# Sharing the residual additions of the two per-layer-embedding stages between the vector engine and gpsimd

A Trainium2 kernel in raw Bass, reviewed for correctness before it was run.

## The reference

~~~python
import jax, jax.numpy as jnp
from jax import lax
import numpy as np
import math
D_MODEL = 1024
BATCH = 1
SEQ = 256
DEPTH = 2
PLE_DIM = 256
N_MIXERS = 2
D_FF = 2816
FFN_HALF = 0.5
MLA_HEADS = 16
MLA_Q_RANK = 512
MLA_KV_RANK = 256
MLA_NOPE = 64
MLA_ROPE = 32
MLA_V = 64
ROPE_THETA = 10000.0
FOX_HEADS = 16
FOX_HEAD_DIM = 64
Q_BLOCK = 128
EPS = 1e-6
N_MLA_LAYERS = (DEPTH + N_MIXERS - 1) // N_MIXERS
N_FOX_LAYERS = DEPTH // N_MIXERS
def rms_norm(x, g):
    xf = x.astype(jnp.float32)
    y = xf * lax.rsqrt(jnp.mean(xf * xf, axis=-1, keepdims=True) + EPS)
    return (y * g.astype(jnp.float32)).astype(x.dtype)
def swiglu(x, w_in, w_out):
    gate, up = jnp.split(x @ w_in, 2, axis=-1)
    return (jax.nn.silu(gate) * up) @ w_out
def rope(x, pos):
    r = x.shape[-1]
    inv_freq = ROPE_THETA ** (-jnp.arange(0, r, 2, dtype=jnp.float32) / r)
    ang = pos.astype(jnp.float32)[:, :, None, None] * inv_freq
    cos = jnp.cos(ang).astype(x.dtype)
    sin = jnp.sin(ang).astype(x.dtype)
    x1, x2 = jnp.split(x, 2, axis=-1)
    return jnp.concatenate([x1 * cos - x2 * sin, x1 * sin + x2 * cos], axis=-1)
def block_causal_attention(q, k, v, decay=None):
    b, s, h, dk = q.shape
    dv = v.shape[-1]
    nb = s // Q_BLOCK
    scale = dk ** -0.5
    qb = q.reshape(b, nb, Q_BLOCK, h, dk).transpose(1, 0, 2, 3, 4)
    blk = jnp.arange(nb)
    k_pos = jnp.arange(s)
    c_k = None if decay is None else decay.transpose(0, 2, 1)
    def attend(qi, i, c_qi):
        logits = jnp.einsum('bqhd,bkhd->bhqk', qi, k).astype(jnp.float32) * scale
        if c_qi is not None:
            logits = logits + c_qi[:, :, :, None] - c_k[:, :, None, :]
        q_pos = i * Q_BLOCK + jnp.arange(Q_BLOCK)
        mask = k_pos[None, :] <= q_pos[:, None]
        logits = jnp.where(mask[None, None], logits, -jnp.inf)
        probs = jax.nn.softmax(logits, axis=-1)
        return jnp.einsum('bhqk,bkhd->bqhd', probs.astype(v.dtype), v)
    if decay is None:
        out = lax.map(lambda a: attend(a[0], a[1], None), (qb, blk))
    else:
        c_qb = decay.reshape(b, nb, Q_BLOCK, h).transpose(1, 0, 3, 2)
        out = lax.map(lambda a: attend(a[0], a[1], a[2]), (qb, blk, c_qb))
    return out.transpose(1, 0, 2, 3, 4).reshape(b, s, h, dv)
def mla_mixer(hn, pos, w_in, g_q_lat, w_uq, g_kv_lat, w_ukv, g_qn, g_kn, w_o):
    b, s, _ = hn.shape
    z = hn @ w_in
    c_q = z[..., :MLA_Q_RANK]
    c_kv = z[..., MLA_Q_RANK:MLA_Q_RANK + MLA_KV_RANK]
    k_pe = z[..., MLA_Q_RANK + MLA_KV_RANK:]
    q = (rms_norm(c_q, g_q_lat) @ w_uq).reshape(b, s, MLA_HEADS, MLA_NOPE + MLA_ROPE)
    kv = (rms_norm(c_kv, g_kv_lat) @ w_ukv).reshape(b, s, MLA_HEADS, MLA_NOPE + MLA_V)
    k_nope, v = kv[..., :MLA_NOPE], kv[..., MLA_NOPE:]
    k_pe_h = jnp.broadcast_to(k_pe[:, :, None, :], (b, s, MLA_HEADS, MLA_ROPE))
    k = jnp.concatenate([k_nope, k_pe_h], axis=-1)
    q = rms_norm(q, g_qn)
    k = rms_norm(k, g_kn)
    q = jnp.concatenate([q[..., :MLA_NOPE], rope(q[..., MLA_NOPE:], pos)], axis=-1)
    k = jnp.concatenate([k[..., :MLA_NOPE], rope(k[..., MLA_NOPE:], pos)], axis=-1)
    o = block_causal_attention(q, k, v)
    return o.reshape(b, s, MLA_HEADS * MLA_V) @ w_o
def fox_mixer(hn, w_in, b_f, g_qn, g_kn, w_o):
    b, s, _ = hn.shape
    hd = FOX_HEADS * FOX_HEAD_DIM
    z = hn @ w_in
    q = z[..., :hd].reshape(b, s, FOX_HEADS, FOX_HEAD_DIM)
    k = z[..., hd:2 * hd].reshape(b, s, FOX_HEADS, FOX_HEAD_DIM)
    v = z[..., 2 * hd:3 * hd].reshape(b, s, FOX_HEADS, FOX_HEAD_DIM)
    f_logit = z[..., 3 * hd:].astype(jnp.float32) + b_f.astype(jnp.float32)
    log_f = jax.nn.log_sigmoid(f_logit)
    decay = jnp.cumsum(log_f, axis=1)
    q = rms_norm(q, g_qn)
    k = rms_norm(k, g_kn)
    o = block_causal_attention(q, k, v, decay)
    return o.reshape(b, s, hd) @ w_o
def first_inputs(seed: int = 0) -> dict:
    key = jax.random.key(seed)
    ks = iter(jax.random.split(key, 40))
    def dense(shape, fan_in):
        return jax.random.normal(next(ks), shape, jnp.float32) * (fan_in ** -0.5)
    def gain(shape):
        return 1.0 + 0.1 * jax.random.normal(next(ks), shape, jnp.float32)
    x = jax.random.normal(next(ks), (BATCH, SEQ, D_MODEL), jnp.float32)
    p = jax.random.normal(next(ks), (DEPTH, BATCH, SEQ, PLE_DIM), jnp.float32)
    positions = jnp.broadcast_to(jnp.arange(SEQ, dtype=jnp.int32), (BATCH, SEQ))
    na, nf = N_MLA_LAYERS, N_FOX_LAYERS
    fox_in = 3 * FOX_HEADS * FOX_HEAD_DIM + FOX_HEADS
    return {
        "x": x,
        "p": p,
        "positions": positions,
        "g_ffn1": gain((DEPTH, D_MODEL)),
        "g_mix": gain((DEPTH, D_MODEL)),
        "g_ffn2": gain((DEPTH, D_MODEL)),
        "g_ple": gain((DEPTH, D_MODEL)),
        "ffn1_w_in": dense((DEPTH, D_MODEL, 2 * D_FF), D_MODEL),
        "ffn1_w_out": dense((DEPTH, D_FF, D_MODEL), D_FF),
        "ffn2_w_in": dense((DEPTH, D_MODEL, 2 * D_FF), D_MODEL),
        "ffn2_w_out": dense((DEPTH, D_FF, D_MODEL), D_FF),
        "ple_w_proj": dense((DEPTH, PLE_DIM, D_MODEL), PLE_DIM),
        "ple_w_gate": dense((DEPTH, D_MODEL, D_MODEL), D_MODEL),
        "mla_w_in": dense((na, D_MODEL, MLA_Q_RANK + MLA_KV_RANK + MLA_ROPE), D_MODEL),
        "mla_g_q_lat": gain((na, MLA_Q_RANK)),
        "mla_w_uq": dense((na, MLA_Q_RANK, MLA_HEADS * (MLA_NOPE + MLA_ROPE)), MLA_Q_RANK),
        "mla_g_kv_lat": gain((na, MLA_KV_RANK)),
        "mla_w_ukv": dense((na, MLA_KV_RANK, MLA_HEADS * (MLA_NOPE + MLA_V)), MLA_KV_RANK),
        "mla_g_qn": gain((na, MLA_NOPE + MLA_ROPE)),
        "mla_g_kn": gain((na, MLA_NOPE + MLA_ROPE)),
        "mla_w_o": dense((na, MLA_HEADS * MLA_V, D_MODEL), MLA_HEADS * MLA_V),
        "fox_w_in": dense((nf, D_MODEL, fox_in), D_MODEL),
        "fox_b_f": jax.random.uniform(next(ks), (nf, FOX_HEADS), jnp.float32, 1.0, 4.0),
        "fox_g_qn": gain((nf, FOX_HEAD_DIM)),
        "fox_g_kn": gain((nf, FOX_HEAD_DIM)),
        "fox_w_o": dense((nf, FOX_HEADS * FOX_HEAD_DIM, D_MODEL), FOX_HEADS * FOX_HEAD_DIM),
    }
def first_block(x, p, positions, g_ffn1, g_mix, g_ffn2, g_ple,
              ffn1_w_in, ffn1_w_out, ffn2_w_in, ffn2_w_out, ple_w_proj, ple_w_gate,
              mla_w_in, mla_g_q_lat, mla_w_uq, mla_g_kv_lat, mla_w_ukv,
              mla_g_qn, mla_g_kn, mla_w_o,
              fox_w_in, fox_b_f, fox_g_qn, fox_g_kn, fox_w_o):
    h = x
    for i in range(DEPTH):
        h = h + FFN_HALF * swiglu(rms_norm(h, g_ffn1[i]), ffn1_w_in[i], ffn1_w_out[i])
        hn = rms_norm(h, g_mix[i])
        j = i // N_MIXERS
        if i % N_MIXERS == 0:
            h = h + mla_mixer(hn, positions, mla_w_in[j], mla_g_q_lat[j], mla_w_uq[j],
                              mla_g_kv_lat[j], mla_w_ukv[j], mla_g_qn[j], mla_g_kn[j],
                              mla_w_o[j])
        else:
            h = h + fox_mixer(hn, fox_w_in[j], fox_b_f[j], fox_g_qn[j], fox_g_kn[j],
                              fox_w_o[j])
        h = h + FFN_HALF * swiglu(rms_norm(h, g_ffn2[i]), ffn2_w_in[i], ffn2_w_out[i])
        gate = jax.nn.sigmoid(rms_norm(h, g_ple[i]) @ ple_w_gate[i])
        h = h + gate * (p[i] @ ple_w_proj[i])
    return h
DEPTH_2 = 1
BRANCH_W = D_MODEL // 2
POOL_WINDOWS = (2, 4, 8, 16)
N_POOL_GROUPS = len(POOL_WINDOWS)
POOL_GROUP_W = BRANCH_W // N_POOL_GROUPS
DILATED_GROUPS = ((128, 1), (512, 4), (2048, 16))
N_ATT_GROUPS = len(DILATED_GROUPS)
HEAD_DIM = 64
HEADS_PER_GROUP = BRANCH_W // HEAD_DIM
N_ATT_HEADS = N_ATT_GROUPS * HEADS_PER_GROUP
QKV_W = N_ATT_HEADS * HEAD_DIM
NUM_BUCKETS = 32
MAX_DISTANCE = 1024
IN_W = 2 * BRANCH_W + 3 * QKV_W + BRANCH_W + 2 * D_MODEL
RMS_EPS = 1e-6
NEG_INF = -1e30
def _rmsnorm(x, g):
    xf = x.astype(jnp.float32)
    r = lax.rsqrt(jnp.mean(xf * xf, axis=-1, keepdims=True) + RMS_EPS)
    return (xf * r).astype(x.dtype) * g
def _t5_bucket(rel):
    nb = NUM_BUCKETS // 2
    ret = (rel > 0).astype(jnp.int32) * nb
    n = jnp.abs(rel)
    max_exact = nb // 2
    nf = jnp.maximum(n, 1).astype(jnp.float32)
    large = max_exact + (jnp.log(nf / max_exact) / math.log(MAX_DISTANCE / max_exact)
                         * (nb - max_exact)).astype(jnp.int32)
    large = jnp.minimum(large, nb - 1)
    return ret + jnp.where(n < max_exact, n, large)
def _multiscale_pool(u, w_pool, pool_scale):
    B, S, _ = u.shape
    ug = u.reshape(B, S, N_POOL_GROUPS, POOL_GROUP_W)
    cs = jnp.cumsum(ug.astype(jnp.float32), axis=1)
    cs = jnp.concatenate([jnp.zeros_like(cs[:, :1]), cs], axis=1)
    pos = jnp.arange(S, dtype=jnp.int32)[:, None]
    half = jnp.array([w // 2 for w in POOL_WINDOWS], dtype=jnp.int32)[None, :]
    lo = jnp.maximum(pos - half, 0)
    hi = jnp.minimum(pos + half - 1, S - 1)
    gidx = jnp.arange(N_POOL_GROUPS, dtype=jnp.int32)[None, :]
    win_sum = cs[:, hi + 1, gidx] - cs[:, lo, gidx]
    count = (hi - lo + 1).astype(jnp.float32)[None, :, :, None]
    pooled = (win_sum / count).astype(u.dtype) - ug
    mixed = jnp.einsum('bsgc,gcd->bsgd', pooled, w_pool)
    return mixed.reshape(B, S, BRANCH_W) * pool_scale
def _dilated_attention(q, k, v, rel_bias):
    B, S = q.shape[0], q.shape[1]
    n_blocks = S // Q_BLOCK
    scale = 1.0 / math.sqrt(HEAD_DIM)
    cfg = []
    for g, (window, dil) in enumerate(DILATED_GROUPS):
        n_side = window // (2 * dil)
        offs = jnp.arange(-n_side, n_side + 1, dtype=jnp.int32) * dil
        bias = rel_bias[_t5_bucket(offs)][:, g * HEADS_PER_GROUP:(g + 1) * HEADS_PER_GROUP]
        cfg.append((offs, bias.T.astype(jnp.float32), k[:, :, g], v[:, :, g]))
    def block(i):
        s0 = i * Q_BLOCK
        qpos = s0 + jnp.arange(Q_BLOCK, dtype=jnp.int32)
        qb = lax.dynamic_slice_in_dim(q, s0, Q_BLOCK, axis=1).astype(jnp.float32) * scale
        lses, outs = [], []
        for g, (offs, bias, kg_all, vg_all) in enumerate(cfg):
            nk = offs.shape[0]
            kpos = qpos[:, None] + offs[None, :]
            valid = (kpos >= 0) & (kpos < S)
            kidx = jnp.clip(kpos, 0, S - 1).reshape(-1)
            kg = jnp.take(kg_all, kidx, axis=1).reshape(B, Q_BLOCK, nk, HEADS_PER_GROUP, HEAD_DIM)
            vg = jnp.take(vg_all, kidx, axis=1).reshape(B, Q_BLOCK, nk, HEADS_PER_GROUP, HEAD_DIM)
            s = jnp.einsum('bqhd,bqkhd->bhqk', qb[:, :, g], kg.astype(jnp.float32))
            s = s + bias[None, :, None, :]
            s = jnp.where(valid[None, None], s, NEG_INF)
            lse = jax.nn.logsumexp(s, axis=-1)
            p = jnp.exp(s - lse[..., None])
            outs.append(jnp.einsum('bhqk,bqkhd->bqhd', p, vg.astype(jnp.float32)))
            lses.append(lse)
        wts = jax.nn.softmax(jnp.stack(lses, axis=0), axis=0)
        wts = jnp.transpose(wts, (0, 1, 3, 2))[..., None]
        out = jnp.sum(wts * jnp.stack(outs, axis=0), axis=0)
        return out.astype(q.dtype)
    o = lax.map(block, jnp.arange(n_blocks, dtype=jnp.int32))
    o = jnp.transpose(o, (1, 0, 2, 3, 4))
    return o.reshape(B, S, HEADS_PER_GROUP * HEAD_DIM)
def second_inputs(seed: int = 0) -> dict:
    key = jax.random.key(seed)
    ks = jax.random.split(key, 12)
    f32 = jnp.float32
    x = jax.random.normal(ks[0], (BATCH, SEQ, D_MODEL), f32)
    norm_gain = 1.0 + 0.05 * jax.random.normal(ks[1], (DEPTH_2, D_MODEL), f32)
    w_in = jax.random.normal(ks[2], (DEPTH_2, D_MODEL, IN_W), f32) * D_MODEL ** -0.5
    b_gate = 0.01 * jax.random.normal(ks[3], (DEPTH_2, 2, D_MODEL), f32)
    rel_bias = 0.5 * jax.random.normal(ks[4], (NUM_BUCKETS, N_ATT_HEADS), f32)
    w_pool = jax.random.normal(ks[5], (DEPTH_2, N_POOL_GROUPS, POOL_GROUP_W, POOL_GROUP_W), f32) * POOL_GROUP_W ** -0.5
    pool_scale = 1.0 + 0.1 * jax.random.normal(ks[6], (DEPTH_2, BRANCH_W), f32)
    w_proj_a = jax.random.normal(ks[7], (DEPTH_2, BRANCH_W, D_MODEL), f32) * BRANCH_W ** -0.5
    w_proj_b = jax.random.normal(ks[8], (DEPTH_2, BRANCH_W, D_MODEL), f32) * BRANCH_W ** -0.5
    w_out = jax.random.normal(ks[9], (DEPTH_2, D_MODEL, D_MODEL), f32) * D_MODEL ** -0.5
    final_gain = 1.0 + 0.05 * jax.random.normal(ks[10], (D_MODEL,), f32)
    return {"x": x, "norm_gain": norm_gain, "w_in": w_in, "b_gate": b_gate,
            "rel_bias": rel_bias, "w_pool": w_pool, "pool_scale": pool_scale,
            "w_proj_a": w_proj_a, "w_proj_b": w_proj_b, "w_out": w_out,
            "final_gain": final_gain}
def second_block(x, norm_gain, w_in, b_gate, rel_bias, w_pool, pool_scale,
              w_proj_a, w_proj_b, w_out, final_gain):
    B, S, D = x.shape
    splits = np.cumsum([BRANCH_W, BRANCH_W, QKV_W, QKV_W, QKV_W, BRANCH_W]).tolist()
    for l in range(DEPTH_2):
        h = _rmsnorm(x, norm_gain[l])
        z = h @ w_in[l]
        a_in, a_gate, q, k, v, b_gp, g_logits = jnp.split(z, splits, axis=-1)
        y_a = (_multiscale_pool(a_in, w_pool[l], pool_scale[l]) * jax.nn.silu(a_gate)) @ w_proj_a[l]
        shp = (B, S, N_ATT_GROUPS, HEADS_PER_GROUP, HEAD_DIM)
        att = _dilated_attention(q.reshape(shp), k.reshape(shp), v.reshape(shp), rel_bias)
        y_b = (att * jax.nn.silu(b_gp)) @ w_proj_b[l]
        gates = jax.nn.sigmoid(g_logits.reshape(B, S, 2, D) + b_gate[l])
        merged = gates[:, :, 0] * y_a + gates[:, :, 1] * y_b
        x = x + merged @ w_out[l]
    return _rmsnorm(x, final_gain)
def setup_inputs(seed=0):
    out = dict(first_inputs(seed))
    for name, value in second_inputs(seed + 1).items():
        if name != "x":
            out[name + "_2"] = value
    return out
def reference(
    x, p, positions, g_ffn1, g_mix, g_ffn2, g_ple, ffn1_w_in, ffn1_w_out, ffn2_w_in, ffn2_w_out,
    ple_w_proj, ple_w_gate, mla_w_in, mla_g_q_lat, mla_w_uq, mla_g_kv_lat, mla_w_ukv, mla_g_qn,
    mla_g_kn, mla_w_o, fox_w_in, fox_b_f, fox_g_qn, fox_g_kn, fox_w_o, norm_gain_2, w_in_2,
    b_gate_2, rel_bias_2, w_pool_2, pool_scale_2, w_proj_a_2, w_proj_b_2, w_out_2, final_gain_2,
):
    x = first_block(
        x, p, positions, g_ffn1, g_mix, g_ffn2, g_ple, ffn1_w_in, ffn1_w_out, ffn2_w_in,
        ffn2_w_out, ple_w_proj, ple_w_gate, mla_w_in, mla_g_q_lat, mla_w_uq, mla_g_kv_lat,
        mla_w_ukv, mla_g_qn, mla_g_kn, mla_w_o, fox_w_in, fox_b_f, fox_g_qn, fox_g_kn, fox_w_o,
    )
    return second_block(
        x, norm_gain_2, w_in_2, b_gate_2, rel_bias_2, w_pool_2, pool_scale_2, w_proj_a_2,
        w_proj_b_2, w_out_2, final_gain_2,
    )
_drawn_inputs = setup_inputs
def setup_inputs(seed=0):
    import zlib
    import numpy as np
    out = dict(_drawn_inputs(seed))
    spreads = {}
    factors = {'mla_g_q_lat': 3.292,
     'mla_g_qn': 3.404,
     'mla_g_kn': 3.43,
     'fox_g_qn': 3.068,
     'fox_g_kn': 2.706,
     'norm_gain_2': 3.971,
     'b_gate_2': 28.701,
     'rel_bias_2': 4.641,
     'pool_scale_2': 3.137}
    for name, (base, spread) in spreads.items():
        noise = np.random.default_rng([zlib.crc32(name.encode()), seed]).standard_normal(out[name].shape)
        drawn = base * np.exp(spread * noise) if base else spread * noise
        out[name] = __import__('jax').numpy.asarray(drawn.astype(out[name].dtype))
    for name, factor in factors.items():
        out[name] = (out[name] * factor).astype(out[name].dtype)
    return out
~~~

## The kernel before

This version passed the check below.

Parts that the change does not touch are left out, as marked.

~~~python
from contextlib import ExitStack
import numpy as np
import concourse.bass as bass
from concourse import mybir
F32 = mybir.dt.float32
F32R = mybir.dt.float32r
BF16 = mybir.dt.bfloat16
I32 = mybir.dt.int32
ALU = mybir.AluOpType
ACT = mybir.ActivationFunctionType
AX = mybir.AxisListType.X
P = 128
S = 256
NT = S // P
D = 1024
DK = D // P
FF = 2816
FCH = FF // 256
PLE = 256
H = 16
QR, KVR, ROPE, NOPE = 512, 256, 32, 64
DQ = NOPE + ROPE
LAT = QR + KVR + ROPE
HD = 64
G3, H8 = 3, 8
NH2 = G3 * H8
EPS = 1e-6
RING = 4
GC = 2048
NEG = -1.0e30
DILATED = ((128, 1), (512, 4), (2048, 16))
POOL_WINDOWS = (2, 4, 8, 16)
G_LAYER, G_QLAT, G_KVLAT, G_NORM2, G_POOL = 32, 64, 68, 70, 78
NORM_GAIN = [0, 8, 16, 24, 32, 40, 48, 56, G_NORM2]
# ... lines 35 to 40 left out
RES, RUN = 4, 64
UNITS = [(0, n) for n in range(4)] + [(1, n) for n in range(2)] + [(2, n) for n in range(2)]
NU = len(UNITS)
U_FILLS = (2 * NU, 2 * NU, 2 * NU, NU)
U_FIRST = 6
WIN_IN = [16 * sum(8 if UNITS[j][0] == 0 else 4 for j in range(i % 2, i + 1, 2)) for i in range(NU)]
B2_COMBINE = U_FIRST + 2 * NU + 2
NRUN = 7 + 2
TAB = NRUN * 128
def plan():
# ... lines 51 to 61 left out
    order = [("n0", "norm"), ("f0", "ffn_t"), ("n1", "norm"), ("mla", "mla"), ("n2", "norm"),
             ("f1", "ffn_p"), ("n3", "norm"), ("p0", "ple"), ("n4", "norm"), ("f2", "ffn"), ("n5", "norm"),
             ("fox", "fox"), ("n6", "norm"), ("f3", "ffn_p"), ("n7", "norm"), ("p1", "ple"), ("n8", "norm"),
             ("b2", "b2")]
    g = q = 0
# ... lines 67 to 75 left out
PLAN, NGROUPS = plan()
# ... lines 77 to 79 left out
HEADS = heads_at()
TABLE_AT = (2, 4, 6)
S_FILL = 10
OT_READS = tuple(HEADS["mla"][1][b] + H for b in range(4))
OT_FILLS = tuple(HEADS["mla"][0][b] + (H // 2, H // 2, H, H)[b] for b in range(4))
B2_END = tuple(HEADS["b2"][1][b] + U_FILLS[b] for b in range(4))
PAIRS = H // 2
MLA_KV, MLA_Q = (4, 7), (5, 6, 8, 9)
MLA_KV_FILL, MLA_Q_FILL = (2, 6), (4, 5, 8, 9)
FOX_CHUNKS = [0, 2, 4, 1, 3, 5]
FOX_AT = {(7, 0): 0, (8, 0): 1, (8, 1): 2, (10, 0): 3, (10, 1): 4, (12, 0): 5, (12, 1): 6}
FOX_REST = 7
FOX_BLOCKS = ((0, 0), (1, 1), (1, 0))
FOX_SPLITS = (8, 10, 12, 16)
# ... lines 94 to 97 left out
def build(nc, I, out):
    with ExitStack() as ctx:
        def sem(name):
            return ctx.enter_context(nc.semaphore(name))
# ... lines 102 to 107 left out
        BASE = (nc.sbuf_base + 63) // 64 * 64
# ... lines 109 to 141 left out
        XB = (BASE + top[0] + 127) // 128 * 128
# ... lines 143 to 158 left out
        x = region()
        gate = x("gate", [P, NT, D])
        x = region()
        qn = x("qn", [P, NT, H * DQ])
# ... lines 163 to 240 left out
        acc_t = ctx.enter_context(nc.psum_tensor("acc", [P, NT, 2, 512], F32))
        M = ctx.enter_context(nc.psum_tensor("misc", [P, 4, 512], F32))
        scratch = nc.dram_tensor("bias_by_offset", (H8, NRUN, RUN, 128), F32, kind="Internal")
        compact = nc.dram_tensor("bias_table", (H8, TAB), F32, kind="Internal")
        decay_d = nc.dram_tensor("decay_rows", (NT, H, P), F32, kind="Internal")
        h_d = nc.dram_tensor("h_by_token", (S, D), F32, kind="Internal")
# ... lines 247 to 267 left out
        proj_ready = sem("proj_ready")
        h_added = sem("h_added")
        sq_done = sem("sq_done")
        rstd_done = sem("rstd_done")
# ... lines 272 to 278 left out
        kv_ready = sem("kv_ready")
        h_half = sem("h_half")
        out_half = sem("out_half")
        sq_half = sem("sq_half")
# ... lines 283 to 347 left out
        def _(sp):
# ... lines 349 to 405 left out
            def ple(name, i):
# ... lines 407 to 409 left out
                wide(g + 4, I["ple_w_proj"][i], 0)
            ple("p0", 0)
            ffn("f2", I["ffn1_w_in"][1], I["ffn1_w_out"][1])
            g = PLAN["fox"][0]
# ... lines 414 to 422 left out
            ffn("f3", I["ffn2_w_in"][1], I["ffn2_w_out"][1])
            ple("p1", 1)
            g = PLAN["b2"][0]
            for c, (what, j) in enumerate(B2_CHUNKS):
# ... lines 427 to 437 left out
        def rows_ready(eng, r, t):
            if r == 0:
                eng.wait_ge(x_in[t], 16)
            elif r in (4, 8):
                eng.wait_ge(h_added, NT * (r // 4 - 1) + t + 1)
            else:
                q = {1: PLAN["f0"][1] + 12, 2: PLAN["mla"][1] + 11 + H, 3: PLAN["f1"][1] + 12,
# ... lines 445 to 458 left out
        BY_FEATURES = [(t, k) for k in range(DK) for t in range(NT)]
        SMALL = 10
        TURN_AT = {"n1": 4}
        FIRST_SILU = {"f0": 0, "f1": 1, "f2": 2, "f3": 3}
        def of(j):
            return hn[:, j // 4, (j % 4) * S:(j % 4 + 1) * S]
        OH = {"mla": 0, "fox": 4, "b2": 4 + PAIRS}
        @block.tensor
        def _(pe):
# ... lines 468 to 521 left out
            def wide_first(g, q, ah_, al_):
                s = g % RING
                for n in range(2):
                    for t in range(NT):
                        open_tile(q + n, t)
                        for k in range(2):
                            r = slice(k * D + n * 512, k * D + (n + 1) * 512)
                            cols = slice(t * P, (t + 1) * P)
                            mm = products(acc(q + n, t), ah_[:, k, cols], al_[:, k, cols], wh[:, s, r], wl[:, s, r],
                                          k == 0, False)
                mm.then_inc(w_used, 1)
            def wide_stage(g0, q, ah_, al_, kts, k_first=0, x_wait=None, between=None, tiled=False):
# ... lines 534 to 537 left out
                for t in range(NT):
# ... lines 539 to 541 left out
                    for j in range(last + 1):
                        if t == 0:
                            wait_group(g0 + j)
                        wide_tile(g0 + j, q, t, ah_, al_, k_first + 2 * j, j == 0, j == last,
                                  between if t and j == last else None, x_wait)
            def turn(b, cols, src, rows=P, m=ident):
                return pe.transpose(M[0:rows, b, cols], src, m[:, :])
            def turn_rows(name, t, rows=h, opened=None):
                rd = opened or PLAN[name][3]
# ... lines 551 to 834 left out
            def ple(name, nname, r, after, r_after):
                g, q, _, _ = PLAN[name]
                fr = PLAN["f1" if name == "p0" else "f3"][3][2]
                ready = x_wait(nname)
                def gate_wait(t, k):
# ... lines 840 to 847 left out
                for t in range(NT):
                    for n in range(2):
                        open_tile(q + 2 + n, t)
                        for k in range(2):
                            if t + n + k == 3 and after == "n8":
                                pe.wait_ge(h_half, 1)
                                turn_half(after, 0, 0)
                            elif t + n + k == 3:
# ... lines 856 to 859 left out
                        mm.then_inc(acc_ready if t == 0 else (proj_ready, w_used)[n], 1)
            ple("p0", "n3", 3, "n4", 4)
            ffn("f2", "n4", 4, "n5", 5)
            g, q, f, r = PLAN["fox"]
# ... lines 864 to 933 left out
            for n in range(1, 6):
                fill = q + fox_fill(n)
                open_acc(fill)
                for k in range(2):
                    w = fox_group(n) + k
                    wait_group(g + w)
                    for half in range(2):
                        for j in range(2 * half, 2 * half + 2):
                            for t in range(NT):
                                cols, wc = slice(t * P, (t + 1) * P), slice(512 * j, 512 * j + 512)
                                mm = products(acc(fill, t), xh[:, 4 * k + j, cols], xl[:, 4 * k + j, cols],
                                              wh[:, (g + w) % RING, wc], wl[:, (g + w) % RING, wc],
                                              k + j == 0, k == 1 and j == 3)
# ... lines 947 to 994 left out
            ffn("f3", "n6", 6, "n7", 7, with_p=1)
            ple("p1", "n7", 7, "n8", 8)
            g, q, f, r = PLAN["b2"]
            hr = HEADS["b2"][1]
# ... lines 999 to 1069 left out
            for c in range(len(B2_CHUNKS)):
                open_acc(q + B2_FILL[c])
                if c == 0:
                    pe.wait_ge(h_half, 2)
                    turn_half("n8", 1, 0)
                    rows_ready(pe, 8, 0)
# ... lines 1076 to 1123 left out
            def half_tile(g0, fill, t, n, ah_, al_, kts, x_wait=None):
                for k in range(kts):
# ... lines 1126 to 1129 left out
                    s, w = (g0 + k // 2) % RING, slice((k % 2) * D + n * 512, (k % 2) * D + (n + 1) * 512)
                    cols = slice(t * P, (t + 1) * P)
                    mm = products(acc(fill, t), ah_[:, k, cols], al_[:, k, cols], wh[:, s, w], wl[:, s, w],
                                  k == 0, k == kts - 1)
                    if t == NT - 1 and n and k % 2:
# ... lines 1135 to 1164 left out
        def _(act):
# ... lines 1166 to 1206 left out
            def round_x(name, r, t, k):
# ... lines 1208 to 1214 left out
                act.activation(x_cols(xh, r, k, t), turned(r, k, t), ACT.Copy,
                               scale=gains[:, c:c + 1]).then_inc(xh_done, 1)
            def norm(name, r, before=None, gate=False):
                for t in range(NT):
                    for k in range(DK):
# ... lines 1220 to 1222 left out
                    if before and t + 1 < NT:
                        before(t + 1)
                    if gate:
                        continue
                    if r == 1 and t:
# ... lines 1228 to 1408 left out
            def ple(name, nname, r, after, r_after):
                g, q, _, _ = PLAN[name]
                def sigmoids(t):
                    for n in range(2):
                        tile_ready(act, q + n, t, g + 3)
                        act.activation(gate[:, t, 512 * n:512 * n + 512], acc(q + n, t), ACT.Sigmoid,
                                       scale=scaled(r, t)).then_inc(acc_read[(q + n) % 2], 1)
                norm(nname, r, lambda t: split_to(g + 4), True)
# ... lines 1417 to 1426 left out
                for t in range(NT):
                    squares(r_after, t)
            ple("p0", "n3", 3, "n4", 4)
            ffn("f2", 4)
            norm("n5", 5)
# ... lines 1432 to 1499 left out
            ffn("f3", 6)
            ple("p1", "n7", 7, "n8", 8)
            g, q, f, r = PLAN["b2"]
            hf = HEADS["b2"][0]
# ... lines 1504 to 1511 left out
            def odd(i):
                if i < NU:
                    grp, n = UNITS[i]
                    for lane in range(2):
                        act.wait_ge(max_done, H + 2 * i + lane + 1)
                        for m in range(2 if grp == 0 else 4):
                            if grp == 0:
                                t, head, cols = m, 2 * n + lane, slice(m * S, m * S + S)
                            else:
                                t, head, cols = m % 2, 4 * n + 2 * (m // 2) + lane, slice(m * P, m * P + P)
                            j = H8 * grp + head
                            e = act.activation(pr2[:, lane, cols], pr2[:, lane, cols], ACT.Exp,
                                               bias=nmx[:, t, j:j + 1], accum_out=rs[:, t, j:j + 1])
                        e.then_inc(exp_done, 1)
# ... lines 1526 to 1587 left out
            for n in range(2):
                fill, cols = q + B2_OUT + n, slice(512 * n, 512 * n + 512)
                act.wait_ge(acc_read[fill % 2], acc_reads(fill))
                act.activation(hn[:, 1, cols], h[:, 1, cols], ACT.Square, accum_out=ssqh[:, n:n + 1])\
                   .then_inc((sq_half, sq_done)[n], 1)
            act.wait_ge(early_y, 1)
# ... lines 1594 to 1597 left out
        def _(dve):
# ... lines 1599 to 1660 left out
            def angles_reduced():
# ... lines 1662 to 1668 left out
                link(dve.tensor_scalar(turns[:, :, :], ang[:, :, :], 1.0 / (2.0 * np.pi), None, ALU.mult))
                link(dve.tensor_scalar(turns[:, :, :], turns[:, :, :], big, None, ALU.add))
                link(dve.tensor_scalar(turns[:, :, :], turns[:, :, :], -big, None, ALU.add))
                c1 = 6.28125
                c2 = float(np.float32(np.round((2 * np.pi - c1) * 2.0 ** 20) / 2.0 ** 20))
                c3 = float(np.float32(2 * np.pi - c1 - c2))
                for part in (c1, c2, c3):
                    link(dve.scalar_tensor_tensor(ang[:, :, :], turns[:, :, :], -part, ang[:, :, :],
                                                  ALU.mult, ALU.add))
                link(dve.tensor_scalar(rc[:, 0, :, :], ang[:, :, :], float(np.pi / 2), None, ALU.add))
                link(dve.tensor_scalar(wrap[:, :, :], rc[:, 0, :, :], float(np.pi), -2.0 * float(np.pi),
                                       ALU.is_gt, ALU.mult))
                link(dve.tensor_tensor(rc[:, 0, :, :], rc[:, 0, :, :], wrap[:, :, :], ALU.add))
                lim = float(np.nextafter(np.float32(np.pi), np.float32(0)))
                link(dve.tensor_scalar(rc[:, 0, :, :], rc[:, 0, :, :], lim, -lim, ALU.min, ALU.max))
# ... lines 1684 to 1705 left out
            def residual(q, g, scale, t):
                for n in range(2):
                    tile_ready(dve, q + n, t, g)
                    part = h[:, t, 512 * n:512 * n + 512]
                    dve.scalar_tensor_tensor(part, acc(q + n, t), scale, part, ALU.mult, ALU.add)\
                       .then_inc(acc_read[(q + n) % 2], 1)
            def next_norm(name, r, q, g, scale, more=1):
# ... lines 1713 to 1799 left out
            def rotate(eng, x1, x2, table, tmp, ln):
                for n, (x, c) in enumerate(((x1, 0), (x2, 1), (x1, 2), (x2, 3))):
                    ln(eng.tensor_tensor(tmp[n], x, table[c], ALU.mult))
                ln(eng.tensor_tensor(x1, tmp[0], tmp[1], ALU.subtract))
                ln(eng.tensor_tensor(x2, tmp[2], tmp[3], ALU.add))
            split_to(g + 5)
            rest_latents(range(4, 6))
# ... lines 1807 to 1813 left out
            def sum_keys(c, t):
                dve.wait_ge(heads_sq, 2 * NT * c + t + 1)
                o = hss[:, 2 + t, 8 * c:8 * c + 8]
                link(dve.tensor_reduce(o, heads3(sqb[:, t, 1024 * c:1024 * c + 512], NOPE), AX, ALU.add))
                dve.tensor_scalar(o, o, kss[:, t:t + 1], None, ALU.add).then_inc(heads_ss, 1)
            def sum_queries(c, t):
                dve.wait_ge(heads_sq, 2 * NT * c + NT + t + 1)
                dve.tensor_reduce(hss[:, t, 8 * c:8 * c + 8], heads3(sqb[:, t, 768 * c:768 * c + 768], DQ),
                                  AX, ALU.add).then_inc(heads_ss, 1)
            def scale_keys(c, t):
                dve.wait_ge(heads_rstd, 2 * NT * c + t + 1)
# ... lines 1825 to 1929 left out
                    copy_turned(3)
                    outputs(2)
                    for t in range(NT):
                        scale_keys(1, t)
                return begin, step
            def rest_rows(done, banks):
                for b in banks:
                    t = b // 2
                    dve.wait_ge(oh_done, done + b + 1)
                    dve.tensor_tensor(xl[:, b % 2::2, t * P:(t + 1) * P],
                                      M[:, b, :].rearrange("p (k n) -> p k n", k=4),
                                      xh[:, b % 2::2, t * P:(t + 1) * P].bitcast(F32), ALU.subtract)\
                       .then_inc(m_read[b], 1)
            def matrix_out(g, q, r, nname):
                residual(q, g + 3, 1.0, 0)
                split_to(g + 6)
                rest(nname, r, 0)
                residual(q, g + 3, 1.0, 1)
                split_to(done[0] + 1)
                rest(nname, r, 1)
            first = done[0]
            begin, step = heads()
            begin()
            for i in range(6, H + 3):
                if i == H + 2:
                    rest_rows(OH["mla"], range(1))
                step(i)
                if i == 6:
                    sum_queries(1, 1)
                elif 7 <= i < 7 + 4 * (g + 14 - first):
                    split_quarter((i - 7) % 4)
            rest_rows(OH["mla"], range(1, 4))
            matrix_out(g + 10, q + 10 + H, 2, "n2")
            ffn("f1", 2, "n3")
            def ple(name, nname, r, after):
                g, q, _, _ = PLAN[name]
                def embed(t, n, between=None):
                    fill = q + 2 + n
                    if t == 0:
                        dve.wait_ge(acc_ready, fill + 1)
                    elif n == 0:
                        dve.wait_ge(proj_ready, 1 if name == "p0" else 2)
                    else:
                        dve.wait_ge(w_used, g + 5)
                    dve.wait_ge(acc_read[(q + n) % 2], acc_reads(q + n))
                    cols = slice(512 * n, 512 * n + 512)
                    dve.tensor_tensor(gate[:, t, cols], acc(fill, t), gate[:, t, cols], ALU.mult)\
                       .then_inc(acc_read[fill % 2], 1)
                    if between:
                        between()
                    dve.wait_ge(acc_read[fill % 2], acc_reads(fill) - 1 + t)
                    e = dve.tensor_tensor(h[:, t, cols], h[:, t, cols], gate[:, t, cols], ALU.add)
                    if n:
                        e.then_inc(h_added, 1)
                    elif name == "p1":
                        e.then_inc(h_half, 1)
                split_to(g + 7)
                embed(0, 0)
                embed(0, 1)
                embed(1, 0)
                if after == "n8":
                    rest_x(after, r + 1, 0, 0, 0)
                    embed(1, 1, lambda: rest_x(after, r + 1, 1, 0, 1))
                    for n, (t, k) in enumerate(BY_FEATURES):
                        if k:
                            rest_x(after, r + 1, t, k, n)
                else:
                    rest(after, r + 1, 0)
                    embed(1, 1)
                    rest(after, r + 1, 1)
                split_to(done[0] + 1)
            ple("p0", "n3", 3, "n4")
            ffn("f2", 4, "n5")
            g, q, f, r = PLAN["fox"]
            split_to(g + 4)
            hf, hr = HEADS["fox"]
            def sum_heads(m):
                for t in range(NT):
                    dve.wait_ge(heads_sq, 8 + 2 * m + t + 1)
                    dve.tensor_reduce(hss[:, t, 8 * (m % 2):8 * (m % 2) + 8], heads3(sqf[:, m % 2, t, :], HD),
                                      AX, ALU.add).then_inc(heads_ss, 1)
            def scale_heads(m):
                n = m + m // 2
                fill = q + fox_fill(n)
                if n == 0:
                    dve.wait_ge(acc_read[fill % 2], acc_reads(fill))
                for t in range(NT):
                    dve.wait_ge(heads_rstd, 8 + 2 * m + t + 1)
                    o = heads3((qf, kf)[m % 2][:, t, 512 * (m // 2):512 * (m // 2) + 512], HD)
                    e = dve.tensor_tensor(o, o if n == 0 else heads3(acc(fill, t), HD),
                                          hrs[:, t, 8 * (m % 2):8 * (m % 2) + 8].unsqueeze(2).to_broadcast([P, 8, HD]),
                                          ALU.mult)
                    if n:
                        e.then_inc(acc_read[fill % 2], 1)
            def part_at(n):
                if n - 1 in FOX_SPLITS:
                    split_half(0)
                    if n == FOX_SPLITS[-1] + 1:
                        split_half(1)
                elif n - 2 in FOX_SPLITS[:-1]:
                    split_half(1)
# ... lines 2031 to 2040 left out
            def odd(i):
# ... lines 2042 to 2052 left out
                if i < PAIRS:
# ... lines 2054 to 2057 left out
                    for lane in range(2):
# ... lines 2059 to 2061 left out
                        dve.tensor_tensor_reduce(pv[:, 0:P], M[:, lane, 0:P], decay[:, 1, head, :], 1.0, 3.0e38,
                                                 ALU.add, ALU.min, nmx[:, 0, head:head + 1])
                        dve.tensor_tensor_reduce(pv[:, P:3 * P].rearrange("p (t k) -> p t k", t=NT),
                                                 M[:, lane, P:3 * P].rearrange("p (t k) -> p t k", t=NT),
                                                 decay[:, :, head, :], 1.0, 3.0e38,
                                                 ALU.add, ALU.min, nmx[:, 1, head:head + 1])\
                           .then_inc(m_read[lane], 1)
                j = i - 1
# ... lines 2070 to 2083 left out
            for t in range(NT):
                e = dve.scalar_tensor_tensor(fl[:, 0, t, :], M[:, 3, t * H:(t + 1) * H], scaled(5, t), bf[:, :],
                                             ALU.mult, ALU.add)
            e.then_inc(m_read[3], 1)
            for n in range(1, 6):
# ... lines 2089 to 2113 left out
            ffn("f3", 6, "n7")
            ple("p1", "n7", 7, "n8")
            g, q, _, _ = PLAN["b2"]
            hf, hr = HEADS["b2"]
# ... lines 2118 to 2125 left out
            def odd(i):
                if i < NU:
                    grp, n = UNITS[i]
                    for lane in range(2):
# ... lines 2130 to 2133 left out
                        if grp == 0:
                            wv = win[:, i % 2, 512 * lane:512 * lane + 512]
                            by = "p (t k) -> p t k"
                            nv = nmx[:, :, 2 * n + lane]
                            e = dve.tensor_tensor(pv, sc, wv, ALU.add)
                            pv = pv.rearrange(by, t=NT)
                        else:
# ... lines 2141 to 2144 left out
                            nv = nmx[:, :, j:j + 3:2].rearrange("p t m -> p m t")
                            e = dve.tensor_tensor(pv, sc, wv.unsqueeze(2).to_broadcast([P, 2, NT, P]), ALU.add)
                        e.then_inc(m_read[lane], 1)
                        dve.wait_ge(m_read[lane], hr[lane] + 2 * i + 2)
# ... lines 2149 to 2162 left out
            def combine():
# ... lines 2164 to 2176 left out
                link(dve.tensor_tensor(c_in, c_e, sm, ALU.mult))
                link(dve.tensor_tensor(den, c_in[:, :, 0, :], c_in[:, :, 1, :], ALU.add))
                link(dve.tensor_tensor(den, den, c_in[:, :, 2, :], ALU.add))
                link(dve.reciprocal(den, den))
                for j in range(G3):
                    e = dve.tensor_tensor(c_in[:, :, j, :], c_e[:, :, j, :], den, ALU.mult)
                e.then_inc(shares, 1)
            for c, (what, j) in enumerate(B2_CHUNKS):
                fill = q + B2_FILL[c]
                for k in range(2):
# ... lines 2187 to 2201 left out
                    if k == 1:
                        for t in range(NT):
# ... lines 2204 to 2207 left out
                            elif what == "g":
                                tile_ready(dve, fill, t, g + w)
                                dve.wait_ge(bg_in, 16)
                                dve.scalar_tensor_tensor(gts[:, t, 512 * j:512 * j + 512], acc(fill, t),
                                                         scaledp(t), bg[:, j, :], ALU.mult, ALU.add)\
                                   .then_inc(acc_read[fill % 2], 1)
                if c == 11:
# ... lines 2215 to 2247 left out
            for t in range(NT):
                for n in range(2):
                    fill = q + B2_PB + n
                    tile_ready(dve, fill, t, g + 35)
                    cols = slice(512 * n, 512 * n + 512)
                    dve.tensor_tensor(orev[:, n, :], acc(fill, t), gts[:, t, D + 512 * n:D + 512 * n + 512],
                                      ALU.mult).then_inc(acc_read[fill % 2], 1)
                    dve.wait_ge(acc_read[fill % 2], acc_reads(fill) - 1 + t)
                    e = dve.tensor_tensor(mg[:, t, cols], mg[:, t, cols], orev[:, n, :], ALU.add)
                e.then_inc(mg_done, 1)
                if t:
# ... lines 2259 to 2270 left out
            halves = [slice(512 * n, 512 * n + 512) for n in range(2)]
            for n, cols in enumerate(halves):
                if n == 0:
                    dve.wait_ge(out_half, 1)
                else:
                    dve.wait_ge(w_used, g + 40)
                dve.tensor_tensor(h[:, 1, cols], acc(q + B2_OUT + n, 1), h[:, 1, cols], ALU.add)\
                   .then_inc(acc_read[(q + B2_OUT + n) % 2], 1)
                if n == 0:
                    dve.wait_ge(sq_half, 1)
                    dve.tensor_tensor(hn[:, 1, cols], h[:, 1, cols], fg[:, cols], ALU.mult).then_inc(early_y, 1)
            dve.scalar_tensor_tensor(hn[:, 1, halves[1]], h[:, 1, halves[1]], scaled(9, 1), fg[:, halves[1]],
                                     ALU.mult, ALU.mult).then_inc(y_done, 1)
        @block.gpsimd
        def _(pool):
# ... lines 2286 to 2290 left out
            def inverse_rms(dst, src, n, width, signal):
                link(pool.tensor_scalar(dst, src, 1.0 / width, EPS, ALU.mult, ALU.add))
                pool.tensor_tensor(dst, dst, mhalf[:, 0:n], ALU.pow).then_inc(signal, 1)
            def norm(r):
# ... lines 2295 to 2297 left out
            link(pool.memset(mhalf[:, :], -0.5))
            pool.wait_ge(piece_in[5], 16)
            pool.dma_start(tri[:, :], I["c_mats"][1]).then_inc(small_in, 16)
            pool.dma_start(causal_f[:, :], I["c_mats"][2]).then_inc(small_in, 16)
            pool.dma_start(onehot[:, :], I["c_onehot"]).then_inc(small_in, 16)
            pool.dma_start(rb[0:32, :], I["rel_bias_2"]).then_inc(small_in, 16)
            for n in range(2):
                pool.dma_start(hraw[HD * n:HD * n + HD, :], I["head_gains"]).then_inc(small_in, 16)
            pool.dma_start(rgain[:, :, :], bass.AP(I["rope_gains"].tensor, 0, [[0, P], [ROPE, 2], [1, ROPE]]))\
               .then_inc(small_in, 16)
            pool.dma_start(bf[:, :], bass.AP(I["fox_b_f"].tensor, 0, [[0, P], [1, H]])).then_inc(small_in, 16)
            pool.dma_start(freq[:, :], bass.AP(I["c_freq"].tensor, 0, [[0, P], [1, 16]])).then_inc(small_in, 16)
            pool.dma_start(posi[:, :], I["pos"]).then_inc(small_in, 16)
            norm(0)
            norm(1)
            for n, (c, width) in enumerate(((1, KVR), (0, QR))):
                for t in range(NT):
                    pool.wait_ge(lat_sq, 2 * t + 2 if n == 0 else 2 * NT + t + 1)
                    inverse_rms(lrs[:, c, t:t + 1], lss[:, c, t:t + 1], 1, width, lat_rstd)
            for c in range(2):
                for t in range(NT):
                    pool.wait_ge(heads_ss, 2 * NT * c + t + 1)
                    inverse_rms(hrs[:, 2 + t, 8 * c:8 * c + 8], hss[:, 2 + t, 8 * c:8 * c + 8], 8, DQ, heads_rstd)
                for t in range(NT):
                    for n in (2 * c, 2 * c + 1):
                        fill = PLAN["mla"][1] + MLA_Q_FILL[n]
                        pool.wait_ge(acc_read[fill % 2], acc_reads(fill))
                    qv = qn[:, t, :].rearrange("p (h d) -> p h d", d=DQ)[:, 8 * c:8 * c + 8]
                    tb = [tab[:, 0, t, j, :].unsqueeze(1).to_broadcast([P, 8, 16]) for j in range(4)]
                    x1, x2 = qv[:, :, NOPE:NOPE + 16], qv[:, :, NOPE + 16:DQ]
                    pool.wait_ge(heads_sq, 2 * NT * c + NT + t + 1)
                    m4 = [rt[:, 2 * t + m // 2, 8 * (m % 2):8 * (m % 2) + 8, :] for m in range(4)]
                    for m, (x, j) in enumerate(((x1, 0), (x2, 1), (x1, 2), (x2, 3))):
                        e = pool.tensor_tensor(m4[m], x, tb[j], ALU.mult)
                    link(e)
                    pool.tensor_tensor(x1, m4[0], m4[1], ALU.subtract)
                    e = pool.tensor_tensor(x2, m4[2], m4[3], ALU.add)
                    if t:
                        e.then_inc(q_rotated, 1)
                    else:
                        link(e)
                for t in range(NT):
                    pool.wait_ge(heads_ss, 2 * NT * c + NT + t + 1)
                    inverse_rms(hrs[:, t, 8 * c:8 * c + 8], hss[:, t, 8 * c:8 * c + 8], 8, DQ, heads_rstd)
            pool.wait_ge(m_ready[3], PLAN["n2"][2][3])
            pool.wait_ge(table_out, 16)
            pool.dma_start(p_n[:, :, :], I["p"][0, 0].rearrange("(t p) n -> p t n", p=P)).then_inc(p_in, 16)
            for j in range(NRUN):
                pool.dma_start(scratch[:, j, :, :], bass.AP(compact, 128 * j, [[TAB, H8], [0, RUN], [1, 128]]))\
                    .then_inc(table_wide, 16)
            for r in range(2, 6):
                norm(r)
            for c in range(4):
                for t in range(NT):
                    pool.wait_ge(heads_ss, 8 + 2 * c + t + 1)
                    o = hrs[:, t, 8 * (c % 2):8 * (c % 2) + 8]
                    link(pool.tensor_scalar(o, hss[:, t, 8 * (c % 2):8 * (c % 2) + 8], 1.0 / HD, EPS,
                                            ALU.mult, ALU.add))
                    link(pool.tensor_tensor(o, o, mhalf[:, 0:8], ALU.pow))
                    pool.tensor_scalar(o, o, rstd[:, t:t + 1], None, ALU.mult).then_inc(heads_rstd, 1)
                if c == 1:
                    pool.wait_ge(m_read[3], HEADS["fox"][1][3])
                    pool.dma_start(decay_d[:, :, :], crows[:, :]).then_inc(decay_out, 16)
                    pool.wait_ge(decay_out, 16)
                    for n in range(NT):
                        pool.dma_start(decay[:, n, :, :], bass.AP(decay_d, (1 - n) * H * P, [[0, P], [1, H * P]]))\
                            .then_inc(decay_in, 16)
            pool.wait_ge(m_ready[3], PLAN["n6"][2][3])
            pool.dma_start(p_n[:, :, :], I["p"][1, 0].rearrange("(t p) n -> p t n", p=P)).then_inc(p_in, 16)
            for r in range(6, 9):
                norm(r)
            q = PLAN["b2"][1]
            hr = HEADS["b2"][1]
            pool.dma_start(bass.AP(h_d, 0, [[D, P], [P * D, NT], [1, D]]), h[:, :, :]).then_inc(h_out, 16)
            for t in range(NT):
                for b in range(2):
                    pool.wait_ge(m_ready[2 * t + b], PLAN["n8"][2][2 * t + b] + 1)
            pool.wait_ge(h_out, 16)
            for n in range(2):
                pool.dma_start(h[RUN * n:RUN * n + RUN, :, :],
                               bass.AP(h_d, n * D, [[RES * D, RUN], [2 * D, NT], [1, D]])).then_inc(hp_in, 16)
            pool.dma_start(bands[:, :, :, :], I["c_bands"]).then_inc(b2_small, 16)
            pool.dma_start(wp[:, :, :], I["w_pool_2"][0].rearrange("g c d -> c g d")).then_inc(b2_small, 16)
            pool.wait_ge(table_wide, 16 * NRUN)
            for i, (grp, n) in enumerate(UNITS):
                if i >= 2:
                    for b in range(2):
                        pool.wait_ge(m_read[b], hr[b] + 2 * (i - 2) + 2)
                wv = win[:, i % 2, :]
                if grp == 0:
                    for lane in range(2):
                        for al in range(2):
                            for t in range(NT):
                                o = 512 * lane + S * t
                                src = RUN * 128 * (NRUN * (2 * n + lane) + 3 - al - 2 * t) + RUN - 1
                                pool.dma_start(wv[RUN * al:RUN * al + RUN, o:o + S]
                                               .rearrange("p (a j) -> p a j", a=RES),
                                               bass.AP(scratch, src, [[127, RUN], [RUN * 128, RES], [1, RUN]]))\
                                    .then_inc(win_in[i % 2], 16)
                else:
                    if i < 6:
                        link(pool.memset(wv[:, 0:512], NEG))
                    for lane in range(2):
                        for al in range(2):
                            src = RUN * 128 * (NRUN * (4 * n + lane) + 6 + grp) + RUN - 1
                            pool.dma_start(wv[RUN * al:RUN * al + RUN, 0:512]
                                           .rearrange("p (l m k) -> p l m k", l=2, m=2)
                                           [:, lane, :, RUN * al:RUN * al + RUN],
                                           bass.AP(scratch, src, [[127, RUN], [2 * RUN * TAB, 2], [1, RUN]]))\
                                .then_inc(win_in[i % 2], 16)
            for b in range(2):
                pool.wait_ge(m_read[b], hr[b] + 2 * NU)
            pool.dma_start(bg[:, :, :], bass.AP(I["b_gate_2"].tensor, 0, [[0, P], [512, 4], [1, 512]]))\
                .then_inc(bg_in, 16)
            pool.wait_ge(m_ready[2], HEADS["b2"][0][2] + 2 * NU)
            pool.dma_start(fg[:, :], bass.AP(I["final_gain_2"].tensor, 0, [[0, P], [1, D]])).then_inc(fg_in, 16)
            c_in = cmb[:, 1, :].rearrange("p (t g h) -> p t g h", t=NT, g=G3)
            pool.wait_ge(shares, 1)
            for j in range(G3):
                dst = orev if j == 0 else otmp
                for t in range(NT):
# ... lines 2419 to 2422 left out
                if j:
                    link(pool.tensor_tensor(orev[:, :, :], orev[:, :, :], otmp[:, :, :], ALU.add))
            fill = q + B2_FILL[11]
            pool.wait_ge(acc_read[fill % 2], acc_reads(fill))
# ... lines 2427 to 2430 left out
            pool.wait_ge(sq_half, 1)
            link(pool.tensor_scalar(ssqh[:, 0:1], ssqh[:, 0:1], 1.0 / D, EPS, ALU.mult, ALU.add))
            pool.wait_ge(sq_done, NT * 9 + 2)
            link(pool.tensor_scalar(rstd[:, 1:2], ssqh[:, 1:2], 1.0 / D, ssqh[:, 0:1], ALU.mult, ALU.add))
            pool.tensor_tensor(rstd[:, 1:2], rstd[:, 1:2], mhalf[:, 0:1], ALU.pow).then_inc(rstd_done, 1)
def constants():
# ... lines 2437 to 2462 left out
_AS_IS = ["x", "p", "ffn1_w_in", "ffn1_w_out", "ffn2_w_in", "ffn2_w_out", "ple_w_proj", "ple_w_gate", "mla_w_in",
          "mla_w_uq", "mla_w_ukv", "mla_w_o", "fox_w_in", "fox_b_f", "fox_w_o", "w_in_2", "b_gate_2",
          "rel_bias_2", "w_pool_2", "w_proj_a_2", "w_proj_b_2", "w_out_2", "final_gain_2"]
_OUTS = [((1, S, D), "float32")]
def kernel(**inputs):
# ... lines 2468 to 2483 left out
    for name, a in arrays.items():
        feed[f"in_{name}_dram"] = a
        I[name] = nc.dram_tensor(f"in_{name}_dram", a.shape, mybir.dt.from_np(a.dtype), kind="ExternalInput").ap()
    out = nc.dram_tensor("out_0_dram", _OUTS[0][0], F32, kind="ExternalOutput").ap()
# ... lines 2488 to 2491 left out
~~~

## The change

In each per-layer-embedding stage the vector engine multiplies the projection by the sigmoid gate and adds the product to `h`, in four quarters. The change keeps all four products and the first and last additions on the vector engine, and moves the additions for (t, n) = (0, 1) and (1, 0) to gpsimd. Gpsimd starts each of its additions when `acc_read` shows the product is written, and reports through `h_added` and `h_half`. The aim is a shorter vector chain before the next norm.

~~~diff
--- before.py
+++ after.py
@@ -1976,8 +1976,12 @@
                     dve.tensor_tensor(gate[:, t, cols], acc(fill, t), gate[:, t, cols], ALU.mult)\
                        .then_inc(acc_read[fill % 2], 1)
                     if between:
                         between()
+                    if t + n == 1:
+                        return
+                    if t:
+                        dve.wait_ge(h_added, NT * (0 if name == "p0" else 1) + 1)
                     dve.wait_ge(acc_read[fill % 2], acc_reads(fill) - 1 + t)
                     e = dve.tensor_tensor(h[:, t, cols], h[:, t, cols], gate[:, t, cols], ALU.add)
                     if n:
                         e.then_inc(h_added, 1)
@@ -2344,9 +2348,18 @@
             pool.dma_start(p_n[:, :, :], I["p"][0, 0].rearrange("(t p) n -> p t n", p=P)).then_inc(p_in, 16)
             for j in range(NRUN):
                 pool.dma_start(scratch[:, j, :, :], bass.AP(compact, 128 * j, [[TAB, H8], [0, RUN], [1, 128]]))\
                     .then_inc(table_wide, 16)
+            def embed(name):
+                q = PLAN[name][1]
+                for t, n in ((0, 1), (1, 0)):
+                    fill, cols = q + 2 + n, slice(512 * n, 512 * n + 512)
+                    pool.wait_ge(acc_read[fill % 2], acc_reads(fill) - 1 + t)
+                    e = pool.tensor_tensor(h[:, t, cols], h[:, t, cols], gate[:, t, cols], ALU.add)
+                    e.then_inc(h_added if n else h_half, 1)
             for r in range(2, 6):
+                if r == 4:
+                    embed("p0")
                 norm(r)
             for c in range(4):
                 for t in range(NT):
                     pool.wait_ge(heads_ss, 8 + 2 * c + t + 1)
@@ -2364,8 +2377,10 @@
                             .then_inc(decay_in, 16)
             pool.wait_ge(m_ready[3], PLAN["n6"][2][3])
             pool.dma_start(p_n[:, :, :], I["p"][1, 0].rearrange("(t p) n -> p t n", p=P)).then_inc(p_in, 16)
             for r in range(6, 9):
+                if r == 8:
+                    embed("p1")
                 norm(r)
             q = PLAN["b2"][1]
             hr = HEADS["b2"][1]
             pool.dma_start(bass.AP(h_d, 0, [[D, P], [P * D, NT], [1, D]]), h[:, :, :]).then_inc(h_out, 16)
~~~

## The check

The check is the build for the chip, then a run in the instruction-level simulator with its race detector on. The run must end, and the outputs must be finite and agree with the reference within bounds. The ways it can end:

A. it passes
B. a data race: two accesses to the same memory (SBUF, PSUM or DRAM) that nothing orders, a PSUM bank conflict among them
C. a semaphore race: a wait that different increments can meet, or an increment or clear that is not ordered with a wait and can change what the wait sees
D. deadlock or hang: instructions wait on each other for ever, whether the build finds the cycle, the simulator stops, or the run times out
E. NaN or inf turns up in an output or on the way
F. wrong values: finite, but they differ from the reference by more than the check allows
G. a read of memory that was never written or still holds another tile's data, or an access out of bounds
H. the build refuses the kernel: no space, an operand or instruction that the hardware rules do not allow, or a check of the builder such as low-precision accumulation
I. the chip stops the program with an error

## The review, before the run

**Products to gpsimd.** Gpsimd's `embed` waits `acc_read[fill % 2]` for `acc_reads(fill) - 1 + t`. The vector product increments that semaphore, and the old vector addition used the same wait. The earlier ACT sigmoid reads of that parity are waited for before the product. The read of `gate` therefore follows its write.

**Deadlock.** In p0 gpsimd runs `norm(3)`, `embed("p0")`, `norm(4)`. The sigmoids need only the row scales from `norm(3)`, and the squares for `norm(4)` come later. P1 has the same shape around `norm(7)` and `norm(8)`. The vector wait on `h_added` needs only gpsimd's (0, 1), whose product is already done. No cycle appears.

**`h_added`.** P0: gpsimd (0, 1) makes 1, the vector engine waits for 1, and its (1, 1) makes 2. P1: 3, then 4, with the matching wait `NT * 1 + 1 = 3`. The values match `rows_ready`, and the two increments are ordered.

**What `h_added` covers.** `rows_ready` for r = 4, t = 1 waits `h_added >= 2` and then allows reads of all of `h[:, 1, :]`. In the old code the vector engine made both additions of row 1, so the increment on (1, 1) covered (1, 0) by program order.

Now (1, 0) is on gpsimd, after (0, 1), and it signals only `h_half`. The vector engine's added wait sees gpsimd's (0, 1) and nothing later. So `h_added == 2` says nothing about gpsimd's write of `h[:, 1, 0:512]`. The ACT squares and PE transposes of row 1 for n4 can read that half with no edge from the write.

The next gpsimd signals are the two `rstd_done` of `norm(4)`: the one for row 1 follows those squares, the one for row 0 is not waited for before the reads of row 1, and neither can order them. Timing probably favours gpsimd, because the vector engine does `rest(after, r + 1, 0)` before (1, 1). That is not an ordering: by the Trainium skill's "Trainium Architecture — The Big Picture", engines synchronise only through semaphores.

**`h_half`.** The old code incremented it only under `elif name == "p1"`: 1 after (0, 0), 2 after (1, 0). The tensor engine's `pe.wait_ge(h_half, 1)` before `turn_half(after, 0, 0)` and `pe.wait_ge(h_half, 2)` before `turn_half("n8", 1, 0)` rely on that.

The gpsimd line `e.then_inc(h_added if n else h_half, 1)` has no test of the stage. The sequence becomes p0 (1, 0) → 1, p1 vector (0, 0) → 2, p1 gpsimd (1, 0) → 3. The wait for 1 is already met by p0, so PE may transpose `h[:, 0, 0:512]` while the vector engine adds to it. The wait for 2 is met by the vector (0, 0), so PE may transpose `h[:, 1, 0:512]` before gpsimd's addition.

No other visible wait restores these edges: the accumulator opening before `turn_half(after, 0, 0)` concerns the sigmoid reads of fill q + 1, and the one before `turn_half("n8", 1, 0)` concerns the vector engine's products of fill q + 2, not gpsimd's addition to `h`. The three increments are mutually ordered, so the semaphore's own sequence is determinate; the memory accesses are what go unordered.

**Other checks.** The four additions write disjoint quarters of `h`. Gpsimd touches only SBUF, so the rule in the skill's "GPSIMD Engine Reference" that it has no PSUM access holds. Shapes are [128, 512] on both sides and the arithmetic is the same. The p1 copy of `h` to `h_d` is issued after `norm(8)`, whose squares follow the vector addition, and after gpsimd's own additions. Later reuse of `gate`'s region is a lesser doubt, since gpsimd's last read signals only `h_half`.

**Least trusted place.** The signal of gpsimd's (1, 0) addition. In p0 no reader of row 1 waits for it, and its extra count releases both p1 waits one increment early. The values may still come out right in simulated time, but the race detector should report the unordered access to `h`, probably already in p0.

Chances: A 4%, B 86%, C 3%, D 2%, E 0.5%, F 3.5%, G 0.5%, H 0.3%, I 0.2%.

Forecast: B

## The result

The version failed with a data race.

~~~text
RaceCondition: Single-core race (core 0)
READ(h_52) without proper synchronization with prior op WRITE(h_52) which is Pool instruction #92, but this READ is only synchronized with Pool instructions through #91.
Prior Instruction I-10339 :  PL TensorTensor wait:S[acc_read0]>=58 out=[dt.float32@h_52_set+1024:[[2048, 128], [1, 512]]] in=[dt.float32@h_52_set+1024:[[2048, 128], [1, 512]], dt.float32@gate_88_set+1024:[[2048, 128], [1, 512]]] op=AluOpType.add  update:S[h_half]++1
Current Instruction I-3109 :  PE Matmult wait:S[m_read3]>=36 out=[dt.float32@misc_set+1024:[[2048, 128], [1, 128]]] in=[dt.float32@ident_56_set:[[128, 128], [1, 128]], dt.float32@h_52_set+1024:[[2048, 128], [1, 128]]] start_tensor_calc=True stop_tensor_calc=True is_transpose=True tile_size=(128, 128) tile_position=(0, 0) 
~~~

## The repair

A later version passed the same check. Against the failing version:

~~~diff
--- before.py
+++ after.py
@@ -272,18 +272,19 @@
         xh_done = sem("xh_done")
         silu_done = sem("silu_done")
         ah_done = sem("ah_done")
         gate_done = sem("gate_done")
         lat_sq = sem("lat_sq")
         lat_rstd = sem("lat_rstd")
         lh_done = sem("lh_done")
         kv_ready = sem("kv_ready")
         h_half = sem("h_half")
+        h_second = sem("h_second")
         out_half = sem("out_half")
         sq_half = sem("sq_half")
         early_y = sem("early_y")
         hi_half = sem("hi_half")
         lo_half = sem("lo_half")
         heads_sq = sem("heads_sq")
         heads_ss = sem("heads_ss")
         heads_rstd = sem("heads_rstd")
         heads_ready = sem("heads_ready")
@@ -1975,18 +1976,19 @@
                     cols = slice(512 * n, 512 * n + 512)
                     dve.tensor_tensor(gate[:, t, cols], acc(fill, t), gate[:, t, cols], ALU.mult)\
                        .then_inc(acc_read[fill % 2], 1)
                     if between:
                         between()
                     if t + n == 1:
                         return
                     if t:
                         dve.wait_ge(h_added, NT * (0 if name == "p0" else 1) + 1)
+                        dve.wait_ge(*((h_second, 1) if name == "p0" else (h_half, 2)))
                     dve.wait_ge(acc_read[fill % 2], acc_reads(fill) - 1 + t)
                     e = dve.tensor_tensor(h[:, t, cols], h[:, t, cols], gate[:, t, cols], ALU.add)
                     if n:
                         e.then_inc(h_added, 1)
                     elif name == "p1":
                         e.then_inc(h_half, 1)
                 split_to(g + 7)
                 embed(0, 0)
                 embed(0, 1)
@@ -2349,19 +2351,19 @@
             for j in range(NRUN):
                 pool.dma_start(scratch[:, j, :, :], bass.AP(compact, 128 * j, [[TAB, H8], [0, RUN], [1, 128]]))\
                     .then_inc(table_wide, 16)
             def embed(name):
                 q = PLAN[name][1]
                 for t, n in ((0, 1), (1, 0)):
                     fill, cols = q + 2 + n, slice(512 * n, 512 * n + 512)
                     pool.wait_ge(acc_read[fill % 2], acc_reads(fill) - 1 + t)
                     e = pool.tensor_tensor(h[:, t, cols], h[:, t, cols], gate[:, t, cols], ALU.add)
-                    e.then_inc(h_added if n else h_half, 1)
+                    e.then_inc(h_added if n else h_second if name == "p0" else h_half, 1)
             for r in range(2, 6):
                 if r == 4:
                     embed("p0")
                 norm(r)
             for c in range(4):
                 for t in range(NT):
                     pool.wait_ge(heads_ss, 8 + 2 * c + t + 1)
                     o = hrs[:, t, 8 * (c % 2):8 * (c % 2) + 8]
                     link(pool.tensor_scalar(o, hss[:, t, 8 * (c % 2):8 * (c % 2) + 8], 1.0 / HD, EPS,
~~~

## Which parts matter

Each of these was run through the same check:

- only the part of the repair at lines 281 to 281 (from `out_half = sem("out_half")`) of the failing version: failed with a data race, as before
- the repair without its part at lines 1984 to 1984 (from `dve.wait_ge(acc_read[fill % 2], acc_reads(fill) - 1 + t)`) of the failing version: failed with a data race, as before
- the repair without its part at lines 2358 to 2358 (from `e.then_inc(h_added if n else h_half, 1)`) of the failing version: deadlocked ("DeadlockException: Deadlock detected! / simulate(): machine quiescent with 27 timeline(s) still parked — deadlock: /   core 0 I-10347: parked on SemWait { wait: SyncWait { sync_type: semaphore, id: 139, ant_name: Some("sq_done"), wait_mode: sem_ge_imm, wait_value: Some(10), wait_reg: None }, receive_overhead_ns: 35 }")

## Why

The fault is a missing edge from gpsimd's addition for (t, n) = (1, 0) to the readers of row 1 of `h`. The failing version moves that addition to gpsimd and ends it with `e.then_inc(h_added if n else h_half, 1)`. With n = 0 it signals `h_half`, never `h_added`.

Readers of row 1 after p0 go through `eng.wait_ge(h_added, NT * (r // 4 - 1) + t + 1)`. For r = 4, t = 1 that is `h_added >= 2`. Count 1 is gpsimd's (0, 1) and count 2 is the vector engine's (1, 1).

Before its (1, 1) addition the vector engine waits `dve.wait_ge(h_added, NT * (0 if name == "p0" else 1) + 1)`, which is 1 in p0. It therefore knows that gpsimd finished (0, 1), and nothing later. Before the change the vector engine made (1, 0) itself, and program order covered it.

The message fits this step by step. A row of `h` holds NT * D = 2048 elements, so offset 1024 with 512 columns is `h[:, 1, 0:512]`, and the update is `S[h_half]++1`. The reader is a PE transpose of `h[:, 1, 0:128]`. It is ordered after Pool #91 but not #92. Gpsimd's embed loop issues (0, 1) directly before (1, 0), which is the chain from #91 through `h_added` to PE, with #92 left outside.

The stage is inferred to be p0. In p1 the visible transposes wait on `h_half`, which would not carry gpsimd's (0, 1). The deadlocked partial run also parks I-10347 on `sq_done` at 10. By the pattern of `NT * 9 + 2` at the end, 10 is NT * 4 + 2, the second row of `norm(4)`. That follows `embed("p0")` closely, and the reported write is I-10339.

A second fault is visible by count in p1. `h_half` becomes 1 in p0, 2 at the vector engine's p1 (0, 0) and 3 at gpsimd's p1 (1, 0). So `pe.wait_ge(h_half, 1)` is met by p0, and `pe.wait_ge(h_half, 2)` is met before gpsimd's p1 addition. No run isolates this one.

The repair has three parts.

- The new vector wait takes `h_second` at 1 in p0 and `h_half` at 2 in p1, before (1, 1). It makes `h_added` at 2 and at 4 cover gpsimd's (1, 0). The repair without it still races, so moving the p0 signal alone is not enough.
- The gpsimd line now signals `h_second` in p0. This feeds the new wait and gives `h_half` back its p1 counts: 1 for (0, 0), 2 for (1, 0).
- The declaration of `h_second` is only a prerequisite. Alone it races as before.

Without the gpsimd line, nothing increments `h_second`. The vector engine stops at its wait for 1 before the p0 (1, 1) addition, and `h_added` stays at 1. The row 1 squares then never run, `sq_done` stays below 10, and the wait on `sq_done` at 10 in `norm(4)`, later in gpsimd's code, parks. That parked wait is a consequence, not the root. This deadlock shows the producer is needed, not that the p1 overcount was a race.

The repair is a cure: it adds a real wait on the completion of the write. The evidence does not settle which race the version without the vector wait reported, whether the p1 half of that wait is needed alone, or whether the failing version's values were wrong.

## On a chip

Yes, it could: PE, and the ACT squares of row 1, could read `h[:, 1, 0:512]` before gpsimd's addition lands and carry wrong values silently into the next norm, depending on timing. This rests on the Trainium skill's "Trainium Architecture — The Big Picture", which says engines synchronise only through semaphores and that unsynchronised access to one memory is a real hazard, and on the code; no chip run is shown.

## The review in hindsight

The review was right in letter and buffer, and in stage as far as the evidence shows. The deciding step asked what the final count proves rather than whether the count is reached: "So `h_added == 2` says nothing about gpsimd's write of `h[:, 1, 0:512]`." It noted beforehand that the vector wait sees gpsimd's (0, 1) "and nothing later". The tool states the same as synchronised through #91 but not #92.

It also guessed "probably already in p0", which the evidence supports. It suggested that timing favours gpsimd; the message does list the gpsimd write as the prior operation.

Its second finding, the extra `h_half` count that releases both p1 waits early, follows from the increments in the code. The repair restores those counts, but no run tested that finding by itself. There is no real flaw in the decisive argument.

## What to carry to other kernels

When part of a sequence of compute writes moves to another engine, a counter whose increments sit on those compute instructions, and that used to cover all of them by program order, covers only the writes that carry its increments or precede them, in the incrementing engine's own order or through that engine's waits. For each wait on such a counter, list every write the readers rely on and trace an edge from each, including those that signal a different semaphore. When a helper serves several stages, keep every stage condition on its increments and recount the semaphore over all stages. Add a new wait and its increment together: here the wait without its increment deadlocked, and the increment without its wait still raced.
